# A change to a kernel

A Trainium2 kernel in Tile. Each change is traced through the code before it is run; then its result is given, and at the end why.

## The inputs

From the reference program:

~~~python
D_MODEL = 1024
BATCH = 1
SEQ = 256
DEPTH = 1
CONV_CH = D_MODEL // 2
CONV_WIDTH = 31
DA_HEADS = 4
DA_HEAD_DIM = 64
DA_V_DIM = 2 * DA_HEAD_DIM
ATTN_W = DA_HEADS * DA_V_DIM
N_BRANCH = 2
COL_CONV = 2 * CONV_CH
COL_Q = DA_HEADS * 2 * DA_HEAD_DIM
COL_K = DA_HEADS * 2 * DA_HEAD_DIM
COL_V = ATTN_W
COL_GATE = N_BRANCH * D_MODEL
IN_COLS = COL_CONV + COL_Q + COL_K + COL_V + COL_GATE
N_GROUPS = 4
EXPERTS_PER_GROUP = 8
N_EXPERTS = N_GROUPS * EXPERTS_PER_GROUP
TOP_K_IN_GROUP = 2
D_EXPERT = D_MODEL // 2
Q_BLOCK = 128
ROW_BLOCK = 128
EPS = 1e-6
HEAD_DIM = 64
GROUP_WIDTH = D_MODEL // 4
MIX_WIDTH = 4 * GROUP_WIDTH
N_GROUP_HEADS = GROUP_WIDTH // HEAD_DIM
SHORT_CONV_K = 3
DSWA_CONFIGS = ((128, 1), (512, 4), (2048, 16))
POOL_WINDOWS = (2, 4, 8, 16)
POOL_GROUP = GROUP_WIDTH // len(POOL_WINDOWS)
ROPE_THETA = 500000.0
ROPE_DIM = HEAD_DIM // 4
MEM_LEN = 256
XA_HEADS = 4
XA_HEAD_DIM = D_MODEL // XA_HEADS
D_FF = ((8 * D_MODEL // 3 + 127) // 128) * 128
def setup_inputs(seed=0):
    out = dict(first_inputs(seed))
    for name, value in second_inputs(seed + 1).items():
        if name != "x":
            out[name + "_2"] = value
    return out
def setup_inputs(seed=0):
    import zlib
    import numpy as np
    out = dict(_drawn_inputs(seed))
    spreads = {}
    factors = {'conv_ln_b': 2.8,
     'lambda_q1': 3.451,
     'b_router_group': 3.178,
     'b_router_expert': 3.179,
     'g_mix_2': 3.519,
     'b_forget_2': 64.0,
     'pool_scale_2': 8.0,
     'g_xa_2': 8.0,
     'g_mem_2': 8.0,
     'g_ffn_2': 18.015}
    for name, (base, spread) in spreads.items():
        noise = np.random.default_rng([zlib.crc32(name.encode()), seed]).standard_normal(out[name].shape)
        drawn = base * np.exp(spread * noise) if base else spread * noise
        out[name] = __import__('jax').numpy.asarray(drawn.astype(out[name].dtype))
    for name, factor in factors.items():
        out[name] = (out[name] * factor).astype(out[name].dtype)
    return out
~~~

## The kernel

This version passes the check below. Parts that the changes do not touch are left out, as marked.

~~~python
import math
from contextlib import ExitStack
import numpy as np
import concourse.bass as bass
import concourse.tile as tile
from concourse import mybir
from concourse.bass import ds
F32 = mybir.dt.float32
F32R = mybir.dt.float32r
I32 = mybir.dt.int32
AF = mybir.ActivationFunctionType
OP = mybir.AluOpType
AX = mybir.AxisListType
PSUM = bass.MemoryType.PSUM
P = 128
T = 256
D = 1024
KT = D // P
# ... lines 19 to 29 left out
KV_PLACE = {36: 2, 52: 2}
# ... lines 31 to 35 left out
LAST = 14
BRANCH_AT = 8
NATURAL = 1
ATT = (2, 1)
# ... lines 40 to 58 stand in the diff
        self.at = {}
        n = 0
        for name, w in spec:
            self.at[name] = (n, w)
            n += w
        self.n = n
PAR = Cols(
# ... lines 66 to 77 left out
def pack_constants():
    c = np.zeros((P, CON.n), np.float32)
    def put(name, a):
        o, w = CON.at[name]
        c[:, o : o + w] = a
    i = np.arange(P)
    put("tri", i[:, None] < i[None, :])
    diag = np.where(i[None, :] <= i[:, None], 0.0, NEG)
    put("causal", np.concatenate([np.zeros((P, P)), diag], 1))
    d = np.arange(T)[:, None] - np.arange(T)[None, :]
    m = ((d <= 128).astype(int) + (d % 4 == 0) + (d % 16 == 0)) * (d >= 0)
    dil = np.concatenate([np.where(m[P:] > 0, 0.0, NEG), m[:P, :P], m[P:]], 1)
    put("iota", np.arange(CAP)[None, :])
    put("rev4", np.arange(4, 0, -1)[None, :])
    put("rev32", np.arange(32, 0, -1)[None, :])
# ... lines 93 to 111 left out
def blocks_N(w):
    return w.reshape(KT, P, 512).transpose(1, 0, 2).reshape(P, -1)
# ... lines 114 to 117 left out
def pack(x):
# ... lines 119 to 123 left out
    def chan(v):
        return v.reshape(-1, P).T
    put("g_attn", chan(f["attn_norm_g"][0]))
    put("g_ffn1", chan(f["ffn_norm_g"][0]))
    put("taps", f["conv_dw_w"][0].reshape(31, 4, P).transpose(2, 1, 0).reshape(P, 124))
# ... lines 129 to 131 left out
    put("q_g", np.tile(f["q_norm_g"][0], 2)[:, None])
    put("k_g", np.tile(f["k_norm_g"][0], 2)[:, None])
    put("sub_g", f["subln_g"][0][:, None])
    lam = np.concatenate([f["lambda_q1"][0], f["lambda_q2"][0], f["lambda_k1"][0], f["lambda_k2"][0]])
    put("b_r", np.concatenate([f["b_router_group"][0], f["b_router_expert"][0]])[None, :])
    wr = np.concatenate([f["w_router_group"][0], f["w_router_expert"][0]], 1)
    put("w_r", wr.reshape(KT, P, 36).transpose(1, 0, 2).reshape(P, -1))
# ... lines 139 to 143 left out
    put("sconv", f["w_sconv_2"][0].reshape(3, 2, P).transpose(2, 1, 0).reshape(P, 6))
    put("ffconv", f["w_ffconv_2"][0].reshape(3, 2, NFF, P).transpose(3, 2, 1, 0).reshape(P, -1))
    o, _ = PAR.at["b_f"]
    par[:8, o] = np.tile(f["b_forget_2"][0], 2)
    w2 = f["w_in_2"][0]
    wf = w2[:, 2304:2308]
    put("w_f", np.concatenate([wf, wf], 1).reshape(KT, P, 8).transpose(1, 0, 2).reshape(P, 64))
    wp = f["w_pool_2"][0].reshape(2, P, 64)
    put("w_pool", wp.transpose(1, 0, 2).reshape(P, 128))
    wi = f["w_in"][0]
    ub = blocks_T(wi[:, :1024]).reshape(P, 2, 4, 1024).transpose(0, 2, 1, 3).reshape(P, -1)
    gb = blocks_T(wi[:, 2560:]).reshape(P, 2, 8, 1024).transpose(0, 2, 1, 3).reshape(P, -1)
    w1 = chunks(
        ub, blocks_N(wi[:, 1024:1536]), blocks_N(wi[:, 1536:2048]), blocks_N(wi[:, 2048:2560]), gb,
        blocks_T(f["w_attn_out"][0], 256), blocks_T(f["w_conv_out"][0], 256), blocks_T(f["w_out"][0]),
# ... lines 159 to 173 stand in the diff
        "par": par,
        "con": con,
        "dil": dil,
        "lam": np.ascontiguousarray(np.broadcast_to(lam, (P, 256))),
        "ident": np.eye(P, dtype=np.float32),
        "gfin": np.ascontiguousarray(np.broadcast_to(f["g_final_2"], (P, D))),
        "w1": w1,
        "w2": w2,
        "wkv": chunks(blocks_T(wk[:, :1024]), blocks_N(wk[:, 1024:1536]), blocks_N(wk[:, 1536:])),
        "wup": chunks(blocks_T(f["w_up_2"][0]).reshape(P, 2, NFF, 1024).transpose(0, 2, 1, 3).reshape(P, -1)),
        "wdn": chunks(f["w_down_2"][0].reshape(NFF, P, D).transpose(1, 0, 2).reshape(P, -1)),
        "mem": f["mem_2"][0],
        "memT": np.ascontiguousarray(f["mem_2"][0].T),
        "pos": np.ascontiguousarray(f["positions_2"][0].reshape(2, P).T),
        "we": we,
        "eye": np.ascontiguousarray(
            np.broadcast_to(np.eye(N_EXP, dtype=np.float32).reshape(N_EXP, 1, N_EXP), (N_EXP, P, N_EXP))
# ... lines 191 to 193 left out
class Rows:
    def __init__(self, at):
        self.at = at
    def __getitem__(self, index):
        return self.at(index[1])[:, index[2]]
class Net:
    def __init__(self, ctx, tc, io, out, probe=None):
        self.ctx, self.tc, self.nc, self.io, self.out = ctx, tc, tc.nc, io, out
# ... lines 202 to 204 left out
        self.blocks = []
# ... lines 206 to 209 left out
        self.horizon = 0
# ... lines 211 to 213 left out
    def t(self, pool, shape, tag, dt=F32, bufs=None):
        kw = {} if bufs is None else {"bufs": bufs}
        return pool.tile(shape, dt, tag=tag, name=self.nm(tag), **kw)
    def bank(self):
        return self.t(self.ps, [P, 512], "ps")
    def k1(self, dt=F32):
        return self.t(self.scratch, [P, T], "k1", dt, K1)
    def k2(self, dt=F32):
        return self.t(self.scratch, [P, 2 * T], "k2", dt, K2)
    def spawn(self, gen, delay=0):
        th = [gen, delay]
        self.threads.append(th)
        return th
# ... lines 227 to 233 left out
    def tick(self):
        for th in list(self.threads):
            if th[1] > 0:
                th[1] -= 1
                continue
            try:
                n = next(th[0])
                th[1] = (n or 1) - 1
            except StopIteration:
                self.threads.remove(th)
    def finish(self, *ths):
        while any(th in self.threads for th in ths):
            for th in ths:
                if th in self.threads:
                    try:
                        next(th[0])
                    except StopIteration:
                        self.threads.remove(th)
# ... lines 252 to 257 left out
    def release(self, *slots):
        for s in slots:
            self.free_slots.append(s[0])
        self.pump()
    def load_next(self):
        key, src = self.coming.pop(0)
        s = self.slot()
        if key == ("w1", 0):
            for c in (slice(0, 1024), slice(1024, 2048)):
                self.nc.sync.dma_start(s[1][:, c], src[:, c])
        else:
            self.nc.sync.dma_start(s[1][:], src)
        self.loaded[key] = s
    def pump(self, limit=None):
        if limit is not None:
            self.limit = limit
        while self.coming and len(self.loaded) < self.limit and self.free_slots:
            self.load_next()
    def take(self, key):
        while key not in self.loaded:
            assert self.coming and self.free_slots, (key, len(self.loaded))
            self.load_next()
        return self.loaded[key][1]
    def done(self, key):
        self.release(self.loaded.pop(key))
# ... lines 283 to 289 stand in the diff
        w = self.take(key)[:, half * 1024 : half * 1024 + 1024]
        r = lambda a: a.rearrange("p (k c) -> p k c", **dict(zip("kc", shape)))
        done = lambda: self.done(key) if last else None
        self.horizon -= 1
        if full:
            self.staged.append((None, (r(w),), done))
# ... lines 296 to 298 left out
        if (key, half) == (("w1", 0), 0):
            self.nc.vector.tensor_copy(hi, w)
        else:
            self.nc.scalar.activation(hi, w, AF.Copy)
# ... lines 303 to 305 left out
        self.staged.append((low, (r(hi), r(lo)), lambda: self.release(s)))
    def complete(self):
        low, parts, release = self.staged.pop(0)
        if low:
            low()
        self.splits.append((parts, release))
    def next_block(self):
        self.fill_splits()
        if not self.splits:
            if not self.staged:
                self.split_next()
            self.complete()
        return self.splits.pop(0)
    def fill_splits(self):
        for _ in range(len(self.staged)):
            self.complete()
        while len(self.splits) + len(self.staged) < AHEAD + 1 and self.horizon > 0 and self.free_slots:
            self.split_next()
    def par(self, name, j=0, w=1):
        o, _ = PAR.at[name]
# ... lines 326 to 336 left out
        for _ in range(3):
# ... lines 338 to 345 left out
        for tt in range(2):
# ... lines 347 to 356 left out
        for tt in range(2):
# ... lines 358 to 365 left out
    def hilo(self, hi, lo, src, scale=None):
        nc = self.nc
        if scale is None:
            nc.scalar.activation(hi, src, AF.Copy)
            nc.vector.tensor_tensor(lo, src, hi.bitcast(F32), OP.subtract)
        else:
            nc.scalar.activation(hi, src, AF.Copy, scale=scale)
            nc.vector.scalar_tensor_tensor(lo, src, scale, hi.bitcast(F32), OP.mult, OP.subtract)
    def mm3(self, out, l, r, start, stop, **kw):
        mm = self.nc.tensor.matmul
        mm(out, l[0], r[0], start=start, stop=False, **kw)
        mm(out, l[0], r[1], start=False, stop=False, **kw)
        mm(out, l[1], r[0], start=False, stop=stop, **kw)
    def projT(self, out, w, h, ks, col=0, start=None, stop=None):
        for k in ks:
            a = k == ks[0] if start is None else start and k == ks[0]
            z = k == ks[-1] if stop is None else stop and k == ks[-1]
            c = slice(col, col + P)
            if len(w) == 1:
                self.nc.tensor.matmul(out, w[0][:, k, c], h[2][:, k, :], start=a, stop=z)
            else:
                self.mm3(out, (w[0][:, k, c], w[1][:, k, c]), (h[0][:, k, :], h[1][:, k, :]), a, z)
    def nextT(self, out, h):
        w, release = self.next_block()
        self.projT(out, w, h, range(KT))
        release()
    def firstT(self, out, h):
        w, release = self.next_block()
        for n, (a, b) in enumerate(((0, 0), (0, 1), (1, 0))):
            for k in range(KT):
                self.nc.tensor.matmul(out, w[a][:, k, :], h[b][:, k, :], start=n + k == 0, stop=n == 2 and k == KT - 1)
        release()
    def partT(self, outs, h, first, rest):
        ws = []
        for o in outs:
            ws.append(self.next_block())
            self.projT(o, ws[-1][0], h, first, stop=False)
            yield None
        self.before_rest()
        for i, (o, (w, release)) in enumerate(zip(outs, ws)):
# ... lines 406 to 425 stand in the diff
        return [a[1][:].rearrange("p (k t) -> p k t", t=T) for a in s], s
    def norm_begin(self, gname):
        n = type("Norm", (), {})()
        n.h, n.slots = self.pair()
        n.g = gname
        n.sum = self.t(self.sm, [P, T], "sq_sum", bufs=2)
# ... lines 432 to 435 left out
    def norm_high(self, n, src, i):
        self.nc.scalar.activation(n.h[0][:, i, :], src, AF.Copy, scale=self.par(n.g, i))
        n.sq[i] = self.k1() if n.sq else n.sum
        self.nc.scalar.activation(n.sq[i][:], src, AF.Square)
    def norm_low(self, n, src, i):
        self.nc.vector.scalar_tensor_tensor(
            n.h[1][:, i, :], src, self.par(n.g, i), n.h[0][:, i, :].bitcast(F32), OP.mult, OP.subtract
        )
        if n.sq[i] is not n.sum:
            self.nc.vector.tensor_tensor(n.sum[:], n.sum[:], n.sq[i][:], OP.add)
    def norm_piece(self, n, src, i):
        self.norm_high(n, src, i)
        yield
        self.norm_low(n, src, i)
    def norm_end(self, n):
        st = self.bank()
        self.stat(st, n.sum, True, True)
# ... lines 453 to 456 left out
    def build(self):
# ... lines 458 to 467 left out
        self.xT = self.cp.tile([P, KT, T], F32, name="xT")
# ... lines 469 to 472 left out
        io = self.io
        xv = io["xT"].rearrange("(i p) t -> p i t", p=P)
        first = PAR.at["g_ffn1"][0]
        nc.scalar.dma_start(self.params[:, :first], io["par"][:, :first])
        for q in range(2):
            nc.sync.dma_start(self.xT[:, 4 * q : 4 * q + 4, :], xv[:, 4 * q : 4 * q + 4, :])
        nc.scalar.dma_start(self.ident[:], io["ident"])
        nc.gpsimd.memset(self.ones[:], 1.0)
        nc.scalar.activation(self.t(self.sm, [P, 2], "var")[:, :1], self.ones[:, :1], AF.Copy)
        full = lambda n: [((n, j), io[n][j]) for j in range(io[n].shape[0])]
        tb, nb, kb = (8, P), (2, 512), (4, 256)
        b1 = self.queue("w1", [tb] * 8 + [nb] * 12 + [tb] * 16 + [kb] * 8 + [tb] * 8)
        bm = self.queue("wkv", [tb] * 8 + [nb] * 8)
        self.blocks = []
        at = 0
        for i in range(0, 56, 4):
            n = KV_PLACE.get(i, 0)
# ... lines 490 to 497 stand in the diff
            if j >= LAG:
                self.blocks += dn[j - LAG : j - LAG + 1]
        self.blocks += dn[NFF - LAG :]
        names = ("w1", "wkv", "w2", "wup", "wdn")
        loads = {k: v for n in names for k, v in full(n)}
# ... lines 503 to 515 stand in the diff
            self.block1()
            self.experts()
            self.block2()
    def block1(self):
# ... lines 520 to 522 left out
        ts = nc.vector.tensor_scalar
        act = nc.scalar.activation
        mm = nc.tensor.matmul
# ... lines 526 to 528 left out
        halves = ((0, slice(0, P)), (1, slice(P, P + T)))
        two = lambda a: a[:].rearrange("p (a t) -> p a t", a=2)
# ... lines 531 to 533 left out
        first = PAR.at["g_ffn1"][0]
        nc.sync.dma_start(self.params[:, first:], self.io["par"][:, first:])
        nc.sync.dma_start(lam_p, self.io["lam"])
        nc.sync.dma_start(self.consts[:], self.io["con"])
        nc.sync.dma_start(self.pos[:], self.io["pos"])
# ... lines 539 to 541 left out
        for i in range(KT):
            act(h[0][:, i, :], xT[:, i, :], AF.Copy, scale=self.par("g_attn", i))
        def low(ks):
            for i in ks:
# ... lines 546 to 550 left out
        for _ in range(2):
# ... lines 552 to 606 left out
        added, last = [0], [None]
# ... lines 608 to 614 left out
        def taps(k):
            for _ in range(min(k, len(pending))):
                at = next((n for n, p in enumerate(pending) if p[0] != last[0]), 0)
# ... lines 618 to 668 left out
        self.kv = self.memory_keys()
# ... lines 670 to 718 left out
        for j in range(2):
            keys(8 + 4 * j)
            pq = [self.bank(), self.bank()]
            for b, _ in enumerate(self.projN(pq, h)):
                if b == 3:
                    qk = self.spawn(normed(j, pq))
                self.tick()
        keys(16)
        pv = [self.bank(), self.bank()]
# ... lines 728 to 730 left out
        for b, _ in enumerate(self.projN(pv, h)):
# ... lines 732 to 786 left out
        def attended(a_hl):
# ... lines 788 to 814 left out
            four = lambda a: a[:].rearrange("p (a b) -> p a b", a=4)
# ... lines 816 to 866 left out
        def watch():
            nonlocal a_slot, c_slot
            self.finish(qk) if qk in self.threads else None
            heads = []
# ... lines 871 to 899 left out
        def finish(mark):
            while mark not in marks or marks[mark] in self.threads:
                self.tick()
# ... lines 903 to 906 left out
        for q in range(4):
            w, release = self.next_block()
# ... lines 909 to 933 left out
        for q in range(4):
            w, release = self.next_block()
# ... lines 936 to 966 left out
        outs = []
# ... lines 968 to 981 left out
    def route(self, pool, raw, rn, res):
        nc = self.nc
        tt_ = nc.vector.tensor_tensor
        ts = nc.vector.tensor_scalar
        red = nc.vector.tensor_reduce
        act = nc.scalar.activation
        mm = nc.tensor.matmul
# ... lines 989 to 997 left out
        for tt in range(2):
            nc.tensor.transpose(pl[:, tt * 36 : tt * 36 + 36], raw[:36, tt * P : tt * P + P], self.ident[:36, :36])
        for tt in range(2):
# ... lines 1001 to 1033 left out
        w2 = tl([P, 2])
# ... lines 1035 to 1045 left out
        for tt in range(2):
            ts(w[:, tt, :], o1[:, tt, :], w1[:, tt : tt + 1], None, OP.mult)
        for tt in range(2):
# ... lines 1049 to 1062 left out
    def overflow(self, h2, w, rk, cnt, cmax):
        tc, nc = self.tc, self.nc
        mm = nc.tensor.matmul
# ... lines 1066 to 1075 left out
    def overflow_expert(self, h2, wo, cnt, g, e):
        tc, nc = self.tc, self.nc
        mm = nc.tensor.matmul
        pool = self.sm
        n = nc.values_load(cnt[0:1, ds(4 * g + e, 1)], min_val=0, max_val=T)
        with tc.If(n > CAP):
            one = pool.tile([P, 1, N_EXP], F32, name=self.nm("one"), tag="one", bufs=1)
            nc.sync.dma_start(one[:], self.io["eye"][ds(4 * g + e, 1)].rearrange("o p c -> p o c"))
            we = pool.tile([P, 2], F32, name=self.nm("we"), tag="over_w", bufs=1)
            sel = pool.tile([P, 2, N_EXP], F32, name=self.nm("sel"), tag="over_sel", bufs=1)
            nc.vector.tensor_tensor(sel[:], wo[:], one[:].to_broadcast([P, 2, N_EXP]), OP.mult)
            nc.vector.tensor_reduce(we[:], sel[:], AX.X, OP.add)
            ks, banks, pt = [self.k2() for _ in range(4)], [self.bank() for _ in range(4)], self.bank()
            def load(j, t):
                nc.sync.dma_start(t[:], self.io["we"][ds(g, 1), j, :, ds(512 * e, 512)].rearrange("o p c -> p (o c)"))
                return t
            for k in range(KT):
                hk = ks[k % 2]
# ... lines 1094 to 1096 left out
                for m in range(2):
                    t = load(8 * m + k, ks[2 + m])
                    for tt in range(2):
                        mm(banks[2 * m + tt][:], hk[:, tt * P : tt * P + P], t[:], start=k == 0, stop=k == 7)
            hT, a, th = ks[:2], ks[2], ks[3]
            for tt in range(2):
                nc.scalar.activation(a[:], banks[tt][:], AF.Copy)
                nc.scalar.activation(th[:], a[:], AF.Tanh, scale=0.5)
                nc.vector.scalar_tensor_tensor(th[:], th[:], 1.0, a[:], OP.add, OP.mult)
                nc.vector.tensor_scalar(a[:], banks[2 + tt][:], we[:, tt : tt + 1], None, OP.mult)
                nc.vector.tensor_tensor(a[:], a[:], th[:], OP.mult)
                for f in range(4):
                    nc.tensor.transpose(pt[:, f * P : f * P + P], a[:, f * P : f * P + P], self.ident[:])
# ... lines 1110 to 1116 stand in the diff
                                banks[i][:, tt * P : tt * P + P], wd[:, i * P : i * P + P], hT[tt][:, f * P : f * P + P],
                                start=f + tt == 0, stop=f == 3, skip_group_check=True,
                            )
                for i in range(4):
                    x = self.xT[:, 4 * half + i, :]
                    nc.vector.tensor_tensor(x, x, banks[i][:, :T], OP.add)
    def angles(self, pool):
        nc = self.nc
        ts = nc.vector.tensor_scalar
# ... lines 1126 to 1133 left out
        for name, shift in (("cos", 0.25), ("sin", 0.0)):
            n = pool.tile([P, 2, 8], F32, name=name + "_n")
            r = pool.tile([P, 2, 8], F32, name=name)
            ts(n[:], a[:], 1.0 / (2 * math.pi), shift, OP.mult, OP.add)
            ts(n[:], n[:], 12582912.0, None, OP.add)
            ts(n[:], n[:], -12582912.0, None, OP.add)
# ... lines 1140 to 1142 left out
            if shift:
                ts(r[:], r[:], math.pi / 2, None, OP.add)
            ts(r[:], r[:], 3.1415925, -3.1415925, OP.min, OP.max)
            nc.scalar.activation(r[:], r[:], AF.Sin)
            res.append(r)
# ... lines 1148 to 1151 left out
        self.mem = slot[1][:].rearrange("p (k t) -> p k t", t=T)
# ... lines 1153 to 1157 left out
        for tt in range(2):
# ... lines 1159 to 1169 left out
    def memory_keys(self):
# ... lines 1171 to 1173 left out
        for i in range(8):
# ... lines 1175 to 1177 left out
            w, release = self.next_block()
            for q in range(4):
                if q:
                    yield
                self.projT(o, w, (None, None, self.mem), (2 * q, 2 * q + 1), start=q == 0, stop=q == 3)
            release()
# ... lines 1184 to 1192 left out
        def keep(n, outs):
            for tt in range(2):
                nc.scalar.activation(
                    self.mv[:, tt, n * 512 : n * 512 + 512], outs[tt][:], AF.Copy, scale=self.mem_rn[:, tt : tt + 1]
# ... lines 1197 to 1199 left out
        for n in range(2):
            outs = [self.bank(), self.bank()]
            for b in range(4):
                w, release = self.next_block()
                for j in range(2):
                    k = 2 * b + j
# ... lines 1206 to 1228 stand in the diff
        self.nc.vector.tensor_tensor(
            oh[:].rearrange("p (t e r) -> p t e r", t=2, e=4),
            rk[:, :, 4 * g : 4 * g + 4].unsqueeze(3).to_broadcast([P, 2, 4, CAP]),
            self.con("iota").unsqueeze(1).unsqueeze(1).to_broadcast([P, 2, 4, CAP]), OP.is_equal,
        )
        return oh
    def experts(self):
        tc, nc = self.tc, self.nc
        mm = nc.tensor.matmul
        act = nc.scalar.activation
        stt = nc.vector.scalar_tensor_tensor
        tt_ = nc.vector.tensor_tensor
        xT = self.xT
        ident = self.ident[:]
        xflat = xT[:].rearrange("p i t -> p (i t)")
# ... lines 1244 to 1247 left out
        def routing():
            raw = self.k1()
            act(raw[:36, :], self.logits[:36, :T], AF.Copy)
# ... lines 1251 to 1269 left out
        for i in range(4 * KV_PLACE[52]):
            next(self.kv)
            self.tick()
            if i == NATURAL:
                nat = self.spawn(natural())
        self.finish(*self.threads)
        w, rk = res["w"], res["rk"]
        def one_hots(g):
            es = slice(4 * g, 4 * g + 4)
            oh = self.one_hot(rk, g) if g else res["oh"]
            ohw = self.k1()
            four = lambda a: a[:].rearrange("p (t e r) -> p t e r", t=2, e=4)
            tt_(four(ohw), four(oh), w[:, :, es].unsqueeze(3).to_broadcast([P, 2, 4, CAP]), OP.mult)
            return oh, ohw
        flat = lambda a, tt: a[:, tt * P : tt * P + P]
        def gather_half(oh, q):
            pg = self.bank()
            for j in range(4):
                k = 4 * q + j
                for tt in range(2):
                    mm(pg[:, j * P : j * P + P], h2[:, tt, k * P : k * P + P], flat(oh, tt), start=tt == 0, stop=tt == 1)
            x = self.k2()
            act(x[:], pg[:], AF.Copy)
            return x
        def gather_back(ohw):
# ... lines 1295 to 1297 left out
            back = self.k1()
            act(back[:], ps[:, :T], AF.Copy)
            return back
        def gather(g):
            oh, ohw = one_hots(g)
            xg = [gather_half(oh, q) for q in range(2)]
# ... lines 1304 to 1316 stand in the diff
                xg, back = nxt
            else:
                oh, ohw = one_hots(0)
                xg = [gather_half(oh, 0)]
# ... lines 1321 to 1327 stand in the diff
                if g == 0 and j == 4:
                    xg.append(gather_half(oh, 1))
                    back = gather_back(ohw)
                if g == 0 and j == BRANCH_AT:
                    self.overflow(h2, w, rk, res["cnt"], res["cmax"])
                    self.pump(RING[3])
                    pgu.append(self.bank())
                t = self.take(("e", g, j))
                for e in range(4):
                    mm(
# ... lines 1338 to 1341 left out
            th = self.k2()
# ... lines 1343 to 1350 left out
            hT = self.k2()
            act(hT[:], pt[:], AF.Copy)
            pd = [self.bank(), self.bank()]
            if g == 7:
# ... lines 1355 to 1365 stand in the diff
                down(g, j)
            for n in range(2):
                yb = self.k2()
                act(yb[:], pd[n][:], AF.Copy)
                for q in range(2):
                    py = self.bank()
                    for i in range(2):
                        c = (2 * q + i) * P
                        mm(py[:, i * T : i * T + T], yb[:, c : c + P], back[:], start=True, stop=True)
# ... lines 1375 to 1414 stand in the diff
    def block2(self):
        self.mixers()
        self.pump(RING[5])
# ... lines 1418 to 1420 left out
    def conv3(self, y, u, taps):
        stt = self.nc.vector.scalar_tensor_tensor
        self.nc.scalar.activation(y, u, AF.Copy, scale=taps[:, 2:3])
# ... lines 1424 to 1426 left out
    def project(self, h, gname, k=0, first=(), rest=()):
# ... lines 1428 to 1433 left out
        outs = [self.bank()[:, :T] for _ in range(k)]
        for i in self.partT(outs, h, first, rest):
            if i is not None:
                last = self.spawn(residual(i, outs[i]))
            self.tick()
        for i in range(k, 8):
            o = self.bank()[:, :T]
            self.nextT(o, h)
            last = self.spawn(residual(i, o))
            self.tick()
        self.finish(last)
        return n
    def mixers(self):
        nc = self.nc
        mm = nc.tensor.matmul
        act = nc.scalar.activation
        ts = nc.vector.tensor_scalar
        stt = nc.vector.scalar_tensor_tensor
        tt_ = nc.vector.tensor_tensor
        ident = self.ident[:]
        cp = self.cp
        halves = ((0, slice(0, P)), (1, slice(P, P + T)))
        n = self.n_mix
        h, rn, rb = n.h, n.rn, n.rb
        self.spawn(self.norm_end(n))
        s1, s2, s3 = self.slot(), self.slot(), self.slot()
        qk = s1[1][:, :1024].rearrange("p (a b c) -> p a b c", a=2, b=8)
# ... lines 1461 to 1463 left out
        def rotary(pq):
            for tt in range(2):
                act(qk[:, tt].rearrange("p a b -> p (a b)"), pq[tt][:], AF.Copy, scale=rn[:, tt : tt + 1])
            yield
            cb, sb = [a[:].unsqueeze(2).to_broadcast([P, 2, 8, 8]) for a in (self.cos, self.sin)]
            r1, r2 = qk[:, :, :, 0:8], qk[:, :, :, 8:16]
            rt = self.k2()[:].rearrange("p (i a b c) -> p i a b c", i=4, a=2, b=8)
# ... lines 1471 to 1478 left out
            for tt in range(2):
                for j in range(4):
                    nc.tensor.transpose(
                        pts[tt][:, j * P : j * P + P], qk[:, tt, 2 * j : 2 * j + 2, :].rearrange("p a b -> p (a b)"), ident
                    )
# ... lines 1484 to 1495 stand in the diff
        row = lambda i: s3[1][:8, i * T : i * T + T]
        left, right = row(0), [row(i) for i in (1, 2, 4, 3)]
        dil = s3[1][:, 5 * T : 5 * T + 640]
        nc.sync.dma_start(dil, self.io["dil"])
        def forget():
            wf = self.k1(F32R)
            self.hilo(wf[:, :64], wf[:, 64:128], self.par("w_f", 0, 64))
# ... lines 1503 to 1505 left out
            for k in range(KT):
                self.mm3(
                    pf[:8, :T], (w_f[:, 0, k, :], w_f[:, 1, k, :]), (h[0][:, k, :], h[1][:, k, :]), k == 0, k == KT - 1
# ... lines 1509 to 1512 left out
            ts(z, z, self.par("b_f")[:8], None, OP.add)
# ... lines 1514 to 1517 left out
            ts(u, e, 1.0, None, OP.add)
# ... lines 1519 to 1535 left out
        def attend(kind, hd):
            src = (qkT, fqk)[kind]
            j = 4 * kind + hd
            rows = slice(64 * (hd % 2), 64 * (hd % 2) + 64)
            q, k = src[rows, hd // 2, :], src[rows, 2 + hd // 2, :]
            s = self.bank()
            last = kind == 0
            mm(s[:, :P], q[:, :P], k[:, :P], start=True, stop=last)
            if kind:
                mm(s[:, :P], left[:, :P], right[hd][:, :P], start=False, stop=True)
            mm(s[:, P : P + T], q[:, P:], k, start=True, stop=last)
            if kind:
                mm(s[:, P : P + T], left[:, P:], right[hd], start=False, stop=True)
            yield
            p = self.k2()
            mx = self.t(self.sm, [P, 2], "mx2")
            for tt, sl in halves:
                mask = self.con("causal", P, P) if tt == 0 else (self.con("causal") if kind else dil[:, :T])
                nc.vector.tensor_tensor_reduce(p[:, sl], s[:, sl], mask, 1.0, -3e38, OP.add, OP.max, mx[:, tt : tt + 1])
            ts(mx[:], mx[:], -0.125, None, OP.mult)
            yield
            for tt, sl in halves:
                kw = {"accum_out": den[:, tt, j : j + 1]} if kind else {}
                act(p[:, sl], p[:, sl], AF.Exp, scale=0.125, bias=mx[:, tt : tt + 1], **kw)
            yield
            if not kind:
                for tt, sl in halves:
                    stt(p[:, sl], p[:, sl], 1.0, dil[:, T:][:, sl], OP.mult, OP.mult, accum_out=den[:, tt, j : j + 1])
                yield
            pt = self.bank()
            for b in range(3):
                nc.tensor.transpose(pt[:, b * P : b * P + P], p[:, b * P : b * P + P], ident)
            yield
            pT = self.k2()
            act(pT[:, :384], pt[:, :384], AF.Copy)
            yield
            if not po:
                po.extend([self.bank(), self.bank()])
            cs = slice(64 * j, 64 * j + 64)
# ... lines 1575 to 1596 stand in the diff
        def means(i, pp):
            pad = [self.k2()[:, : 16 + T] for _ in range(2)]
            nc.gpsimd.memset(pad[0][:, :16], 0.0)
            nc.gpsimd.memset(pad[1][:, :16], 0.0)
            own = self.k1()
            tt_(pad[0][:, 16:], pp, rb[:], OP.mult)
            yield
            act(own[:], pad[0][:, 16:], AF.Copy)
            cur, w = 0, 1
            for _ in range(2 * i + 1):
# ... lines 1607 to 1610 left out
            zp = self.k1()
# ... lines 1612 to 1614 left out
            ts(zp[:, 16:], zp[:, 16:], self.con("winv", i, 1), None, OP.mult)
            tt_(zp[:], zp[:], own[:], OP.subtract)
            yield
            py = self.bank()
            for g in range(2):
                rows = slice(64 * g, 64 * g + 64)
                mm(py[rows, :T], self.par("w_pool", 64 * i, 64)[rows], zp[rows, :], start=True, stop=True)
            yield
            act(m_hi[:, 6 + i, :], py[:, :T], AF.Copy, scale=self.par("p_scale", i))
            yield
            stt(m_lo[:, 6 + i, :], py[:, :T], self.par("p_scale", i), m_hi[:, 6 + i, :].bitcast(F32), OP.mult, OP.subtract)
        self.finish(fg)
        shorts = []
        for i in range(2):
            if i % 2 == 0:
                pp = self.bank()
# ... lines 1631 to 1637 stand in the diff
            tt_(
                hb[:].rearrange("p (a t) -> p a t", a=2), pa[:].rearrange("p (a t) -> p a t", a=2),
                rb[:].unsqueeze(1).to_broadcast([P, 2, T]), OP.mult,
            )
            ch = self.k1()
# ... lines 1643 to 1645 left out
            y = self.k1()
            for _ in self.conv3(y[:], ch[:], self.par("sconv", 3 * i, 3)):
                yield
            tt_(y[:], y[:], hb[:, T:], OP.mult)
            yield
            act(m_hi[:, i, :], y[:], AF.Copy)
            yield
            tt_(m_lo[:, i, :], y[:], m_hi[:, i, :].bitcast(F32), OP.subtract)
# ... lines 1654 to 1662 stand in the diff
            shorts.append(self.spawn(short(i, pa, pc)))
            self.tick()
        def attended():
            while any(th in self.threads for th in heads):
                yield
            nc.vector.reciprocal(den[:], den[:])
            on = [self.k2(), self.k2()]
# ... lines 1670 to 1680 left out
            parts = [(slice(tt * P, tt * P + P), pts[tt][:].rearrange("p (j t) -> p j t", j=4)) for tt in range(2)]
            for sl, pt in parts:
                act(m_hi[:, 2:6, sl], pt, AF.Copy)
            yield
# ... lines 1685 to 1692 stand in the diff
        def first_products():
            self.n_xa = self.project(m_hl, "g_xa", MIX_PART, (0, 1, 6, 7), (2, 3, 4, 5))
        self.before_rest = lambda: self.finish(out)
        first_products()
        self.release(s1, s2, s3)
        self.release(*m_slots)
        self.probe("x3", self.xT[:])
    def cross(self):
        nc = self.nc
        mm = nc.tensor.matmul
        act = nc.scalar.activation
        ts = nc.vector.tensor_scalar
        tt_ = nc.vector.tensor_tensor
        n = self.n_xa
        h, rn, rb = n.h, n.rn, n.rb
        o_hl, o_slots = self.pair()
        three = lambda a: a[:].rearrange("p (j t) -> p j t", j=2)
        def head(hd, pq):
            q = self.k2()
            tt_(three(q), three(pq), rb[:].unsqueeze(1).to_broadcast([P, 2, T]), OP.mult)
            yield
            s = self.bank()
            for tt in range(2):
                for j in range(2):
                    mm(
# ... lines 1718 to 1723 left out
            ts(mx[:], mx[:], -0.0625, None, OP.mult)
# ... lines 1725 to 1752 left out
            two = slice(2 * hd, 2 * hd + 2)
# ... lines 1754 to 1756 left out
        heads = []
        for hd in range(4):
            pq = self.bank()
# ... lines 1760 to 1774 left out
    def feed_forward(self):
# ... lines 1776 to 1778 left out
        tt_ = nc.vector.tensor_tensor
# ... lines 1780 to 1827 left out
        def products(js, ws, fh, tt, cs=(0, 1)):
# ... lines 1829 to 1843 left out
        def by_token():
            for q in range(4):
# ... lines 1846 to 1850 left out
                act(xn[:, tt, c * P : c * P + 512], pt[:], AF.Copy)
                yield
        def sums(tt, c, ss):
            x = xn[:, tt, c * 512 : c * 512 + 512]
            stt(x, acc[tt][c][:], 0.5, x, OP.mult, OP.add)
            act(self.k2()[:], x, AF.Square, accum_out=ss[:, c : c + 1])
# ... lines 1857 to 1870 left out
        for j in range(NFF):
            raise_(j)
            if j == LAG:
                self.spawn(by_token())
# ... lines 1875 to 1877 left out
            lower(j)
        js = list(range(NFF - LAST_PAIRS, NFF))
        ws, fh = take_pairs(js)
# ... lines 1881 to 1888 stand in the diff
            sums(0, c, ss)
        y = scale_of(ss)
        for c in range(2):
            o = self.k2()
# ... lines 1893 to 1895 left out
        for c in range(2):
            two(1, c, 0, n + 1)
            sums(1, c, ss)
        o = [self.k2(), self.k2()]
# ... lines 1900 to 1902 left out
        act(o[1][:], o[1][:], AF.Copy, scale=y)
        for c in range(2):
            give(1, c, o[c])
def trainium_kernel(tc, io, out, probe=None):
    with ExitStack() as ctx:
        Net(ctx, tc, io, out, probe).build()
def kernel(**inputs):
# ... lines 1910 to 1913 left out
    io = {
# ... lines 1915 to 1918 left out
    with tile.TileContext(nc) as tc:
        trainium_kernel(tc, io, out)
    r = _run(nc, [arrays], core_ids=[0])
    return np.ascontiguousarray(r.results[0]["out_0_dram"])[None]
~~~

## The check

Each version is built for the chip and then run in the instruction-level simulator with its race detector on. The run must end, and the outputs must be finite and agree with the reference within bounds. A version can fail by a data race, a semaphore race, a deadlock, NaN or inf, wrong values, a read of memory that it has not written, or a refusal by the build. The simulator fills memory that was never written with NaN and refuses most reads of bytes that still belong to an earlier tile. Tile gives a tile its slot at its first write; tiles of one tag take their slots in the order in which the code first writes them, while other ready work may be reordered; a deadlock over slots is found when the kernel is built.

## Change 1, to the kernel above

~~~diff
--- before.py
+++ after.py
@@ -40,19 +40,16 @@
 LNY = (1, 1, 1, 1, 1, 1, 1)
 SQ_ACT = 0
 QN_ACT = 0
-AHEAD_OF_LAST = (1, 4)
 MEM_AT = 12
 FILL = 1
-MOE_KV = 8
-MOE_AT = 6
+MOE_KV = {4: 4, 6: 8}
 RANK = 4
-V_PLACE = 3
+EARLY = 2
 MIX_PART = 3
 XA_PART = 4
 FULL = [('w1', 8), ('w1', 9), ('w1', 11), ('w1', 13), ('w1', 15), ('w1', 17), ('w1', 19)]
 NACT = 0
 ACT_EVERY = 2
-KV_EARLY = sum(KV_PLACE.values()) + MOE_KV
 LAM_INIT = 0.8 - 0.6 * math.exp(-0.3 * 0)
 class Cols:
     def __init__(self, spec):
@@ -159,15 +156,18 @@
     )
     w2 = f["w_in_2"][0]
     pa = blocks_T(w2[:, :768]).reshape(P, 3, 2, 1024).transpose(0, 2, 1, 3).reshape(P, -1)
+    qk, va = blocks_N(w2[:, 768:1280]), blocks_N(np.concatenate([w2[:, 1280:1536], w2[:, 2048:2304]], 1))
+    in_turn = [a[:, 1024 * b : 1024 * b + 1024] for b in range(EARLY) for a in (qk, va)]
     w2 = chunks(
-        blocks_N(w2[:, 768:1280]), blocks_N(np.concatenate([w2[:, 1280:1536], w2[:, 2048:2304]], 1)),
+        *in_turn, qk[:, 1024 * EARLY :], va[:, 1024 * EARLY :],
         blocks_T(w2[:, 1536:2048]), blocks_T(w2[:, 2308:]), pa,
         blocks_T(f["w_out_2"][0]), blocks_T(f["w_xq_2"][0]), blocks_T(f["w_xo_2"][0]),
     )
     wk = f["w_xkv_2"][0]
     eg, eu, ed = f["w_gate_e"][0], f["w_up_e"][0], f["w_down_e"][0]
     four = lambda a, k, n: a.reshape(8, 4, k, P, n, 512).transpose(0, 4, 2, 3, 1, 5).reshape(8, k * n, P, 2048)
-    we = np.concatenate([four(eg, KT, 1), four(eu, KT, 1), four(ed, 4, 2)], 1)
+    quarters = ed.reshape(8, 4, 2, 2, P, 4, 256).transpose(0, 5, 2, 4, 3, 1, 6).reshape(8, 8, P, 2048)
+    we = np.concatenate([four(eg, KT, 1), four(eu, KT, 1), quarters], 1)
     con, dil = pack_constants()
     arrays = {
         "xT": np.ascontiguousarray(f["x"][0].T),
@@ -283,7 +283,7 @@
     def queue(self, name, shapes):
         n = len(shapes)
         return [
-            ((name, j // 2), j % 2, s, j % 2 == 1 or j == n - 1, (name == "wkv" and j < KV_EARLY) or (name, j) in FULL) for j, s in enumerate(shapes)
+            ((name, j // 2), j % 2, s, j % 2 == 1 or j == n - 1, name == "wkv" or (name, j) in FULL) for j, s in enumerate(shapes)
         ]
     def split_next(self):
         key, half, shape, last, full = self.blocks.pop(0)
@@ -406,20 +406,22 @@
             self.projT(o, w, h, rest, start=False)
             release()
             yield i
+    def block_N(self, outs, h, b):
+        w, release = self.next_block()
+        for j in range(2):
+            k = 2 * b + j
+            for tt in range(2):
+                s = slice(tt * P, tt * P + P)
+                if len(w) == 1:
+                    self.nc.tensor.matmul(outs[tt][:], h[2][:, k, s], w[0][:, j, :], start=k == 0, stop=k == 7)
+                else:
+                    self.mm3(
+                        outs[tt][:], (h[0][:, k, s], h[1][:, k, s]), (w[0][:, j, :], w[1][:, j, :]), k == 0, k == 7
+                    )
+        release()
     def projN(self, outs, h):
         for b in range(4):
-            w, release = self.next_block()
-            for j in range(2):
-                k = 2 * b + j
-                for tt in range(2):
-                    s = slice(tt * P, tt * P + P)
-                    if len(w) == 1:
-                        self.nc.tensor.matmul(outs[tt][:], h[2][:, k, s], w[0][:, j, :], start=k == 0, stop=k == 7)
-                    else:
-                        self.mm3(
-                            outs[tt][:], (h[0][:, k, s], h[1][:, k, s]), (w[0][:, j, :], w[1][:, j, :]), k == 0, k == 7
-                        )
-            release()
+            self.block_N(outs, h, b)
             yield
     def pair(self):
         s = [self.slot(F32R), self.slot(F32R)]
@@ -490,8 +492,7 @@
             self.blocks += bm[at : at + n] + b1[i : i + 4]
             at += n
         w2 = self.queue("w2", [nb] * 8 + [tb] * 36)
-        late = KV_EARLY + V_PLACE
-        self.blocks += bm[at:late] + w2[:20] + bm[late:] + w2[20:]
+        self.blocks += bm[at:] + w2
         up, dn = self.queue("wup", [tb] * 2 * NFF), self.queue("wdn", [(1, D)] * NFF)
         for j in range(NFF):
             self.blocks += up[2 * j : 2 * j + 2]
@@ -503,13 +504,17 @@
         self.coming = [(k, loads[k]) for k in dict.fromkeys(b[0] for b in self.blocks)]
         kv_early = sum(KV_PLACE.values())
         n1 = 26 + kv_early // 2
-        of_experts = [(("e", g, j), io["we"][g, j]) for g in range(8) for j in range(24)]
-        i = 24 * MOE_AT + 16
-        n2 = n1 + (MOE_KV + 1) // 2
-        n, m = AHEAD_OF_LAST
-        of_kv, early = self.coming[n1:n2], self.coming[n2 : n2 + n]
-        m = len(of_experts) - m
-        self.coming[n1 : n2 + n] = of_experts[:i] + of_kv + of_experts[i:m] + early + of_experts[m:]
+        of_experts = [[(("e", g, j), io["we"][g, j]) for j in range(24)] for g in range(8)]
+        mixed, at = [], n1
+        for g, e in enumerate(of_experts):
+            n = MOE_KV.get(g, 0) // 2
+            mixed += e[:16] + self.coming[at : at + n]
+            at += n
+            if g == 7:
+                mixed += self.coming[at : at + EARLY]
+                at += EARLY
+            mixed += e[16:]
+        self.coming[n1:at] = mixed
         with tc.manual_schedule():
             self.horizon = 52 + sum(KV_PLACE.values())
             self.pump(2)
@@ -1110,7 +1115,10 @@
                 nc.vector.tensor_copy(hT[tt][:], pt[:])
             for half in range(2):
                 for f in range(4):
-                    wd = load(16 + 4 * half + f, ks[2 + f % 2])
+                    wd = ks[2 + f % 2]
+                    for q in range(2):
+                        src = self.io["we"][ds(g, 1), 16 + 4 * half + 2 * q + f // 2, :, ds(1024 * (f % 2) + 256 * e, 256)]
+                        nc.sync.dma_start(wd[:, q * T : q * T + T], src.rearrange("o p c -> p (o c)"))
                     for i in range(4):
                         for tt in range(2):
                             mm(
@@ -1206,23 +1214,13 @@
                     for tt in range(2):
                         ts = slice(tt * P, tt * P + P)
                         kw = dict(start=k == 0, stop=k == KT - 1)
-                        if len(w) == 1:
-                            nc.tensor.matmul(outs[tt][:], self.mem[:, k, ts], w[0][:, j, :], **kw)
-                        else:
-                            self.mm3(
-                                outs[tt][:], [a[:, k, ts] for a in self.mem_hl], [a[:, j, :] for a in w], **kw
-                            )
+                        nc.tensor.matmul(outs[tt][:], self.mem[:, k, ts], w[0][:, j, :], **kw)
                         if not (j and tt):
                             yield
                 release()
                 if b == 3:
                     self.after(0, lambda n=n, outs=outs: keep(n, outs))
                 yield
-        self.release(*self.mem_slots)
-    def memory_split(self):
-        self.mem_hl, self.mem_slots = self.pair()
-        for q in range(4):
-            self.hilo(*[a[:, 2 * q : 2 * q + 2, :] for a in self.mem_hl], self.mem[:, 2 * q : 2 * q + 2, :])
         self.release(self.mem_slot)
     def one_hot(self, rk, g):
         oh = self.k1()
@@ -1304,13 +1302,16 @@
             return xg, gather_back(ohw)
         self.limit = 0
         def down(g, j):
-            n, f = j // 4, j % 4
+            q = j // 2
             t = self.take(("e", g, 16 + j))
-            for e in range(4):
-                mm(
-                    pd[n][32 * e : 32 * e + 32, :], hT[:, f * P + 32 * e : f * P + 32 * e + 32],
-                    t[:, 512 * e : 512 * e + 512], start=f == 0, stop=f == 3,
-                )
+            for i in range(2):
+                f = 2 * (j % 2) + i
+                for e in range(4):
+                    mm(
+                        pd[q // 2][32 * e : 32 * e + 32, q % 2 * T : q % 2 * T + T],
+                        hT[:, f * P + 32 * e : f * P + 32 * e + 32], t[:, 1024 * i + T * e : 1024 * i + T * e + T],
+                        start=q % 2 + f == 0, stop=f == 3, skip_group_check=True,
+                    )
             self.done(("e", g, 16 + j))
         for g in range(8):
             if g:
@@ -1321,7 +1322,7 @@
             pgu = [self.bank()]
             if g:
                 pgu.append(self.bank())
-            if g == MOE_AT:
+            if g == 6:
                 self.pump(LAST)
             for j in range(16):
                 m, k = j // 8, j % 8
@@ -1355,11 +1356,9 @@
                 self.release(h2_slot)
                 self.pump(RING[4])
                 break
-            if g == MOE_AT:
-                for _ in range(4 * MOE_KV):
-                    next(self.kv)
-                    self.tick()
-                self.memory_split()
+            for _ in range(4 * MOE_KV.get(g, 0)):
+                next(self.kv)
+                self.tick()
             if g == 1:
                 self.cos, self.sin = self.angles(self.cp)
             for j in range(8):
@@ -1375,40 +1374,42 @@
                     s = slice((2 * n + q) * 512, (2 * n + q) * 512 + 512)
                     tt_(xflat[:, s], xflat[:, s], py[:], OP.add)
         n2 = self.n_mix = self.norm_begin("g_mix")
-        def back_half(n):
-            yb = self.k2()
-            act(yb[:], pd[n][:], AF.Copy)
-            yield
-            pys = []
-            for q in range(2):
-                py = self.bank()
-                for i in range(2):
-                    c = 2 * q + i
-                    mm(py[:, i * T : i * T + T], yb[:, c * P : c * P + P], back[:], start=True, stop=True)
-                pys.append(py)
-            yield
-            for q in range(2):
-                s = slice((2 * n + q) * 512, (2 * n + q) * 512 + 512)
-                tt_(xflat[:, s], xflat[:, s], pys[q][:], OP.add)
-            ks = range(4 * n, 4 * n + 4)
-            for k in ks:
+        def back_quarter(q):
+            yb = self.k1()
+            act(yb[:], pd[q // 2][:, q % 2 * T : q % 2 * T + T], AF.Copy)
+            yield
+            py = self.bank()
+            for i in range(2):
+                mm(py[:, i * T : i * T + T], yb[:, i * P : i * P + P], back[:], start=True, stop=True)
+            yield
+            s = slice(q * 512, q * 512 + 512)
+            tt_(xflat[:, s], xflat[:, s], py[:], OP.add)
+            for k in (2 * q, 2 * q + 1):
                 self.norm_high(n2, xT[:, k, :], k)
-            for k in ks:
+            for k in (2 * q, 2 * q + 1):
                 self.norm_low(n2, xT[:, k, :], k)
+        self.horizon = 2 * EARLY
+        self.fill_splits()
+        self.fill_splits()
+        self.pq, self.pv = [[self.bank(), self.bank()] for _ in range(2)]
+        def early(outs, b):
+            self.block_N(outs, n2.h, b)
+            self.tick()
         for j in range(8):
             down(7, j)
+            if j == 7:
+                self.horizon = len(self.blocks)
+            if j % 2:
+                last = self.spawn(back_quarter(j // 2))
+                self.tick()
             if j == 3:
-                self.horizon = 2 * AHEAD_OF_LAST[0]
-                self.spawn(back_half(0))
-            self.tick()
-            if j >= 3:
-                self.fill_splits()
-        last = self.spawn(back_half(1))
-        for i in range(4 * V_PLACE):
-            next(self.kv)
-            self.tick()
-            if i == 3:
-                self.horizon = len(self.blocks)
+                early(self.pq, 0)
+            elif j == 4:
+                early(self.pv, 0)
+            elif j == 6:
+                self.tick()
+        early(self.pq, 1)
+        early(self.pv, 1)
         self.finish(last)
         self.horizon = len(self.blocks)
         self.probe("x2", xT[:])
@@ -1484,12 +1485,12 @@
             yield
             for tt in range(2):
                 act(qkT[:, :, tt * P : tt * P + P], pts[tt][:].rearrange("p (j t) -> p j t", j=4), AF.Copy)
-        pq = [self.bank(), self.bank()]
-        for b, _ in enumerate(self.projN(pq, h)):
+        pq, pv = self.pq, self.pv
+        for b in range(EARLY, 4):
+            self.block_N(pq, h, b)
             if b == 3:
                 rope = self.spawn(rotary(pq))
             self.tick()
-        pv = [self.bank(), self.bank()]
         def keep_v():
             for tt in range(2):
                 act(v[:, tt, :], pv[tt][:], AF.Copy, scale=rn[:, tt : tt + 1])
@@ -1575,22 +1576,23 @@
             mm(po[0][:, cs], pT[:, 0:P], v[:, 0, cs], start=True, stop=True)
             mm(po[1][:, cs], pT[:, P : 2 * P], v[:, 0, cs], start=True, stop=False)
             mm(po[1][:, cs], pT[:, 2 * P : 3 * P], v[:, 1, cs], start=False, stop=True)
-        for b, _ in enumerate(self.projN(pv, h)):
-            if b == 0:
+        for b in range(EARLY, 4):
+            self.block_N(pv, h, b)
+            if b == EARLY:
                 fg = self.spawn(forget())
             if b == 3:
                 self.after(0, keep_v)
-                self.finish(rope)
-                heads = [self.spawn(attend(0, 0))]
             self.tick()
+        heads = []
         for j in range(4):
             if j % 2 == 0:
                 pq = self.bank()
             o = pq[:, j % 2 * T : j % 2 * T + T]
             self.nextT(o, h)
             self.after(0, lambda j=j, o=o: tt_(fqk[:, j, :], o, rb[:], OP.mult))
-            if j < 3:
-                heads.append(self.spawn(attend(0, j + 1)))
+            if j:
+                self.finish(rope)
+                heads.append(self.spawn(attend(0, j - 1)))
             self.tick()
         m_hl, m_slots = self.pair()
         m_hi, m_lo = m_hl
@@ -1631,7 +1633,7 @@
             o = pp[:, i * T : i * T + T]
             self.nextT(o, h)
             shorts.append(self.spawn(means(i, o)))
-            heads.append(self.spawn(attend(1, i)))
+            heads.append(self.spawn(attend(*((0, 3), (1, 0))[i])))
             self.tick()
         def short(i, pa, pc):
             hb = self.k2()
@@ -1654,9 +1656,11 @@
         for i in range(2):
             pa = self.bank()
             self.nextT(pa[:, :T], h)
-            heads.append(self.spawn(attend(1, 2 + i)))
+            heads.append(self.spawn(attend(1, 1 + i)))
             self.tick()
             self.nextT(pa[:, T:], h)
+            if i:
+                heads.append(self.spawn(attend(1, 3)))
             self.tick()
             pc = self.bank()
             self.nextT(pc[:, :T], h)
@@ -1685,8 +1689,6 @@
             for sl, pt in parts:
                 tt_(m_lo[:, 2:6, sl], pt, m_hi[:, 2:6, sl].bitcast(F32), OP.subtract)
         out = self.spawn(attended())
-        for _ in self.kv:
-            self.tick()
         while any(th in self.threads for th in shorts):
             self.tick()
         self.release(*n.slots)
@@ -1881,8 +1883,9 @@
         two = lambda tt, c, a, b: products(js[a:b], ws[a:b], fh[a:b], tt, (c,))
         act(self.t(self.sm, [P, 2], "var")[:, :1], self.ones[:, :1], AF.Sqrt)
         n = LAST_PAIRS - 1
-        for c in range(2):
-            two(0, c, 0, n)
+        for j in range(n):
+            for c in range(2):
+                two(0, c, j, j + 1)
         ss = self.t(self.sm, [P, 2], "xmx")
         for c in range(2):
             two(0, c, n, n + 1)
~~~

### Trace

1. The diff, in order.
 - Constants: `AHEAD_OF_LAST`, `MOE_AT`, `V_PLACE`, `KV_EARLY` go; `MOE_KV = {4: 4, 6: 8}` and `EARLY = 2` come.
 - `w2` packing: the first two q/k and v blocks alternate. `we`: down weights packed by quarters of 256 columns.
 - `queue`: every `wkv` block is full precision.
 - `block_N` is cut out of `projN`.
 - `self.blocks` and `self.coming` get a new order.
 - `overflow_expert`: down weights come by two DMAs of 256 columns into `ks[2 + f % 2]`.
 - `memory_keys`: the split branch and `memory_split` go; `mem_slot` is released at the generator's end.
 - `down`: by quarter into half banks of `pd`.
 - Last expert group: `back_quarter` on k1 tiles, early `block_N` into `self.pq`, `self.pv` (4 banks), new ticks.
 - `mixers`: starts at block `EARLY`, attention heads spawned later, the drain of `self.kv` removed.
 - `feed_forward`: order of pairs and column halves.

2. Down packing. `ed` splits into group, e, a, b, p, q, c with row 128·(2a+b)+p and column 256q+c. After the transpose the chunk is 2q+a and the column is 1024b+256e+c. `down` has `q = j // 2`, `f = 2 * (j % 2) + i`, column `1024 * i + T * e`. For j=0: q=0, f=0,1. For j=3: q=1, f=2,3. For j=7: q=3, f=2,3. All match, so the values are right.

3. Do the accumulation flags survive two quarters in one bank? `start=q % 2 + f == 0` holds only for q even, f=0, once per 32-partition quadrant e. The Trainium skill's PSUM page says that such a start clears the bits of the whole 2 KiB bank on that quadrant, and that a later matmul without it overwrites where the bit is clear. Columns 256 to 511 at q odd, f=0 therefore overwrite, then f=1..3 add. The first quarter's data stays, since only its bits were cleared, before it was written. Closed.

4. Overflow loads. The chunk is `16 + 4 * half + 2 * q + f // 2`, the column `1024 * (f % 2) + 256 * e`. For half=1, q=1, f=3: chunk 23, offset 1024+256e, which is quarter 3, a=1, b=1. Both halves of the 512-column `wd` are written before the matmuls read it. Closed.

5. Block order. `wkv` has 16 blocks; `KV_PLACE` uses 4 and `MOE_KV` 12. Four steps a block give 16 steps at g=4 and 32 at g=6, then `w2` follows. The packed order of `w2` is qk0, va0, qk1, va1, qk2, qk3, va2, va3. Consumption is pq 0, pv 0, pq 1, pv 1, pq 2-3, pv 2-3. These agree. In `coming`, 2 chunks go into g=4, 4 into g=6, and `EARLY` = 2 chunks of `w2` into g=7, which carry the four early blocks. Closed.

6. Is `mem_slot` ever released? The 64 steps stop at the last `yield`; `self.release(self.mem_slot)` needs one more, and the `for _ in self.kv` loop is removed. On the printed counts one slot stays held. `keep` for n=1 is queued before the last yield, so `mv` is complete. Whether a later `take` or `slot` runs short depends on the slot count and `RING`, left out. This stays open, without a shown failure.

7. Is `n2.h` written before the early products read it? `block_N(self.pq, n2.h, 0)` reads, for j=0,1, `h[0][:, k, s]` and `h[1][:, k, s]` with k=0,1. These w2 blocks are split, as `FULL` names only w1 and the rule covers only wkv, so `len(w)` is 2. The writers are `norm_high` and `norm_low` for `(2 * q, 2 * q + 1)` in `back_quarter(0)`, in its third part, after two yields.

8. The ticks by hand. `spawn` only appends; `tick` makes one `next` per thread with delay 0, and a bare yield leaves the delay at 0.
 - j=0: `down`, no tick.
 - j=1: `down`, spawn quarter 0, tick 1: quarter 0 issues the `yb` copy and yields.
 - j=2: `down`; `j % 2` is 0, and neither 3, 4 nor 6 matches, so no tick.
 - j=3: `down`, spawn quarter 1, tick 2: quarter 0 issues the two `py` matmuls and yields; quarter 1 copies. Then `early(self.pq, 0)` calls `block_N` at once, and only afterwards `self.tick()`, tick 3, in which quarter 0 adds into `xflat` and writes `h` for k=0,1.
 The reading matmuls are thus issued in the program before the only printed writes of those slices.

9. Does another call advance the thread in between? `down` calls `take`, `mm` and `done`; `done` calls `release` and `pump`, which only load. `block_N` calls `next_block`, which calls `fill_splits`, `complete` and `split_next`; none of their printed lines ticks. The two `fill_splits` calls before the loop precede the spawn. No step closes the gap.

10. Could dependency tracking reorder it? The dependencies come from the order of the instructions in the code: a write issued after a read waits for the read, never the reverse. `norm_begin` takes `n.h` by `self.pair()`, fresh slots; its four left-out lines come before any residual exists and cannot hold the normalised values. At the read, `n.h` slices 0 and 1 have no writer, and their bytes are unwritten or belong to the slot's earlier tile.

11. The other early blocks. `early(self.pv, 0)` at j=4 comes after tick 3, so k=0,1 exist. Quarter 1 runs at tick 2 (copy), tick 3 (matmuls), tick 4 (inside the early call of j=4: norm), so k=2,3 stand before `early(self.pq, 1)`. Quarter 2 runs at j=5, 6, 7; quarter 3 at j=7 and in the two last early calls. Only the first early product is too soon. Quarter 2 gets its middle step from the tick at j=6; quarter 0 gets none at j=2.

12. Mixers. `heads` spawns (0,0), (0,1), (0,2) for j=1..3, then (0,3), (1,0), (1,1), (1,2), (1,3): eight in all. `rope` is finished first. The last layer reorders sums only between c=0 and c=1, and each keeps its own order. Closed.

13. Weighing. The possible slot shortage of step 6 hangs on unseen numbers. The read in step 8 occurs on every schedule, since it follows from the program's own order. The forecast is a refused read of unwritten or foreign bytes by the first `block_N` for `self.pq`; a refusal already in the build is the lesser chance.

Verdict before the run: it reads memory that it has not written, or goes out of bounds (chance of passing: 4 in 100).

### Result

The version read memory that it had not written, or went out of bounds.

~~~text
RuntimeError: Attempt to read data for sbuf tensor slot6_653_4459 (id: 510) accessed memory that's potentially conflicting with
  - slot6_621_4306 (line 216, 
~~~

## Trying a fix

Steps 7, 8 and 10 found this fault. The tensor read, slot6_653_4459, is likely a half of `n2.h`, and slot6_621_4306 the earlier tile still holding its bytes. The message is cut after line 216. Quarter 0 needs one more tick, at j=2, as j=6 gives quarter 2.

~~~diff
--- before.py
+++ after.py
@@ -1407,5 +1407,5 @@
             elif j == 4:
                 early(self.pv, 0)
-            elif j == 6:
+            elif j in (2, 6):
                 self.tick()
         early(self.pq, 1)
~~~

Quarter 0 now copies at j=1, multiplies at j=2 and writes slices 0 and 1 in the first tick of j=3, before `early(self.pq, 0)`. Slices 2 and 3 still come before the second blocks. The first `py` takes its bank before `pq` and `pv` are written, a small change of bank order. The unreleased `mem_slot` did not stop the build. A fault in the mixers hidden by the first remains the main risk. Chance of passing: 85 in 100.

The patched version passed the check.

The run confirms that the tick at j=2 suffices; the patched version was not run on a chip. The patch cures the fault: every early product keeps its place in the code and none is given up. The forecast's "a small change of bank order" is false: the failing version also issued the first `py` before `early(self.pq, 0)`. Another place to mend is `self.release(self.mem_slot)`, by the printed counts still not reached.

## Why change 1 failed

The stated check decides the case: most reads of bytes that still belong to an earlier tile are refused, as this one was, and a read placed before its write in the code is not made to wait for it. Before the change `self.finish(last)` stood ahead of every product of this input, so all its slices were written first.

A chip would be harmed too (not run): the matmuls would multiply leftover bytes into `self.pq`, and no later line redoes k=0,1.

The trace in hindsight. Steps 7 and 8 decided it: two ticks before the product, where three are needed.

Step 10 is false in "before any residual exists": groups 0 to 6 have already been added into `xflat`, and only group 7's share is missing. The finding stands. Step 10 also reasons about left-out lines of `norm_begin`.

Step 6 rests on left-out lines, for the steps of `self.kv` taken in `block1` and for the slot count. The patched version passed with those lines unchanged, so a slot held there, if it is held, did not fail the check.

To carry over. When a product is moved ahead into a loop of generator threads, count the ticks each producer has had before the product's call, or finish the producer there, and note whether the helper ticks before or after it issues its reads.
